# A change to a kernel

A Trainium2 kernel in Tile. Each change is traced through the code before it is run; then its result is given, and at the end why.

## The inputs

From the reference program:

~~~python
D_MODEL = 1024
BATCH = 1
SEQ = 512
DEPTH = 1
HEAD_DIM = 64
N_BRANCHES = 4
BRANCH_WIDTH = D_MODEL // 4
A_HEADS = BRANCH_WIDTH // HEAD_DIM
A_PATTERNS = ((128, 1), (512, 4), (2048, 16))
A_BLOCK = 128
B_HEADS = BRANCH_WIDTH // HEAD_DIM
B_LATENT = D_MODEL // 16
IDX_HEADS = 8
IDX_DIM = 32
TOPK_MAX = 256
TOPK_DIV = 4
Q_BLOCK = 128
C_HEADS = 4
C_KEY_DIM = 32
C_VAL_DIM = BRANCH_WIDTH // C_HEADS
C_GATE_RANK = 16
C_GATE_TAU = 16.0
C_CHUNK = 64
D_HEADS = 4
D_HEAD_SIZE = BRANCH_WIDTH // D_HEADS
D_DECAY_RANK = 16
D_ICLR_RANK = 16
D_GATE_RANK = 32
D_GN_EPS = 64e-5
D_IN_WIDTH = 3 * BRANCH_WIDTH + D_DECAY_RANK + D_ICLR_RANK + D_GATE_RANK
RPB_BUCKETS = 32
RPB_MAX_DIST = 2048
RPB_HEADS = A_HEADS + B_HEADS
MOE_GROUPS = 4
MOE_PER_GROUP = 8
MOE_EXPERTS = MOE_GROUPS * MOE_PER_GROUP
MOE_TOPK = 2
MOE_HIDDEN = 256
DN_ALPHA = (2 * DEPTH) ** 0.25
DN_BETA = (8 * DEPTH) ** -0.25
LN_EPS = 1e-5
IN_WIDTH = sum(w for _, w in IN_SPLITS)
DEPTH_2 = 2
N_BRANCH = 5
def setup_inputs(seed=0):
    out = dict(first_inputs(seed))
    for name, value in second_inputs(seed + 1).items():
        if name != "x":
            out[name + "_2"] = value
    return out
def setup_inputs(seed=0):
    import zlib
    import numpy as np
    out = dict(_drawn_inputs(seed))
    spreads = {}
    factors = {'d_k_k': 63.464,
     'd_gn_b': 8.0,
     'router_g_bias': 3.477,
     'router_e_bias': 4.204,
     'conf_dw_b_2': 10.548,
     'conf_ln_b_2': 18.536,
     'attn_sink_2': 64.0,
     'mem_norm_2': 8.0,
     'hg_lb_logits_2': 7.68,
     'hg_onorm_2': 4.719,
     'conf_ln_g_2': 7.368,
     'rel_bias_2': 4.814}
    for name, (base, spread) in spreads.items():
        noise = np.random.default_rng([zlib.crc32(name.encode()), seed]).standard_normal(out[name].shape)
        drawn = base * np.exp(spread * noise) if base else spread * noise
        out[name] = jnp.asarray(drawn.astype(out[name].dtype))
    for name, factor in factors.items():
        out[name] = (out[name] * factor).astype(out[name].dtype)
    return out
~~~

## The kernel

This version passes the check below. Parts that the changes do not touch are left out, as marked.

~~~python
import math
from contextlib import ExitStack
import numpy as np
import concourse.bass as bass
import concourse.tile as tile
from concourse import mybir
from concourse._compat import with_exitstack
F32 = mybir.dt.float32
F16 = mybir.dt.float16
I32 = mybir.dt.int32
U32 = mybir.dt.uint32
AF = mybir.ActivationFunctionType
# ... lines 13 to 21 left out
RAWB, HLB = 2, 3
MR, MH = 6, 3
# ... lines 24 to 38 left out
def consts():
# ... lines 40 to 51 left out
    m1.append(np.concatenate([incl, strict], 1))
# ... lines 53 to 55 left out
    m1.append(same64 & incl)
# ... lines 57 to 91 left out
for _name, _w in (("mem", 8), ("dw", 62), ("dwb", 2), ("lng", 2), ("lnb", 2), ("sc", 6), ("on", 1), ("lb", 8)):
# ... lines 93 to 95 left out
def pack(inp):
# ... lines 97 to 118 left out
    def put(name, a):
        p[:a.shape[0], P1[name][0]:P1[name][0] + a.shape[1]] = a
# ... lines 121 to 158 left out
    wm = g("w_mem_kv_2")
    f["wm2"] = wm.reshape(2, 8, 128, 2, 256).transpose(0, 3, 2, 1, 4).reshape(2, 2, 128, 2048)
    f["mem"] = g("mem_2")[0].reshape(2, 128, 1024).transpose(1, 0, 2)
    p2 = np.zeros((2, 128, P2_W), np.float32)
    for l in range(2):
        def put2(name, a):
            p2[l, :, P2[name][0]:P2[name][1]] = a
        put2("mem", vec2(g("mem_norm_2")[l]))
# ... lines 167 to 171 left out
        put2("on", np.tile(g("hg_onorm_2")[l], 2)[:, None])
# ... lines 173 to 180 left out
class Kern:
    def __init__(self, ctx, tc, I, O, dbg):
        self.ctx, self.tc, self.I, self.O, self.dbg = ctx, tc, I, O, dbg
        nc = self.nc = tc.nc
        self.V, self.A, self.T, self.G, self.S = nc.vector, nc.scalar, nc.tensor, nc.gpsimd, nc.sync
        self.cp = ctx.enter_context(tc.tile_pool(name="cp", bufs=1))
        self.wp = ctx.enter_context(tc.tile_pool(name="wp", bufs=3))
        self.pm = ctx.enter_context(tc.tile_pool(name="pm", bufs=1, space=PSUM))
# ... lines 189 to 192 left out
    def gtile(self, name, tag, shape=(128, 512), dt=F32):
        self.uid += 1
        return self.pg.tile(list(shape), dt, name=f"{name}{self.uid}", tag=tag, bufs=self.GB[tag])
    def open_mid(self):
# ... lines 197 to 199 left out
        self.mr = self.mp_es.enter_context(self.tc.tile_pool(name="mr", bufs=1, reuse_waits="tile"))
        self.mp = self.mp_es.enter_context(self.tc.tile_pool(name="mp", bufs=1, reuse_waits="tile"))
    def sec(self, name):
        if self.dbg is not None and "_sec" in self.dbg:
            self.dbg["_sec"].append((self.nc.next_id(), name))
# ... lines 205 to 212 left out
        bufs = bufs or {"mm": 2, "mx": 2, "pd": 3, "o": 1}[tag]
        return self.pm.tile([128, 512], F32, tag=tag, name=f"{tag}{self.uid}", bufs=bufs)
    def unit(self, src, n=2048, pool=None, rb=None, hb=None, hpool=None, gp=None, rtag="raw"):
        self.uid += 1
        pool, hpool = pool or self.wp, hpool or self.wp
        raw = pool.tile([128, 2048], F32, tag=rtag, name=f"raw{self.uid}", bufs=rb or RAWB)
        self.S.dma_start(raw[:, :n], src)
        hi = hpool.tile([128, 2048], F16, tag="hi", name=f"hi{self.uid}", bufs=hb or HLB)
        lo = hpool.tile([128, 2048], F16, tag="lo", name=f"lo{self.uid}", bufs=hb or HLB)
        if gp:
            with self.tc.issue_after(gp["A"].ins):
                self.A.activation(hi[:, :n], raw[:, :n], AF.Copy, scale=WS)
                r = self.A.activation(raw[:, :n], raw[:, :n], AF.Copy, scale=WS)
            gp["A"] = r
            with self.tc.issue_after(gp["G"].ins):
                self.G.tensor_tensor(lo[:, :n], raw[:, :n], hi[:, :n], op=OP.subtract)
        else:
            self.A.activation(hi[:, :n], raw[:, :n], AF.Copy, scale=WS)
            self.V.scalar_tensor_tensor(lo[:, :n], raw[:, :n], WS, hi[:, :n], op0=OP.mult, op1=OP.subtract)
        return hi, lo
    def unit8(self, src, **kw):
        hi, lo = self.unit(src, **kw)
# ... lines 235 to 240 left out
    def pipeline(self, jobs, front, mid, back):
        prev = None
        for job in [*jobs, None]:
            s, t = [], []
            for hh in range(2):
                if job:
                    s.append(front(*job, hh))
                if prev:
                    t.append(mid(*prev[0], hh, prev[1][hh]))
# ... lines 250 to 261 left out
    def split(self, hi, lo, src, s):
        r = self.A.activation(hi, src, AF.Copy, scale=s)
        self.V.scalar_tensor_tensor(lo, src, s, hi, op0=OP.mult, op1=OP.subtract)
# ... lines 265 to 276 left out
def phase1(K):
    tc, nc, I = K.tc, K.nc, K.I
    V, A, T, G, S = K.V, K.A, K.T, K.G, K.S
# ... lines 280 to 283 left out
    TB = {"d": 12, "zl": 2, "M": 2, "mk": 2, "ds": 8, "X1": 6, "XX": 2, "Z": 2, "st": 2, "RA": 1,
          "pa": 6, "v": 1, "pb": 5, "s": 3, "pt": 2, "w": 4, "sm": 8, "m8": 2, "bias": 2}
    def big(name, shape, dt=F32):
        return pp.tile(list(shape), dt, name=name, tag=name, bufs=1)
    def tt(name, tag, shape=(128, 512), dt=F32):
        if tag in K.GB:
            return K.gtile(name, tag, shape, dt)
        K.uid += 1
        return pp.tile(list(shape), dt, name=f"{name}{K.uid}", tag=tag, bufs=TB[tag])
    v3 = lambda t: t.rearrange("p (c t) -> p c t", t=128)
    c8 = lambda t: t.rearrange("p (c t) -> p c t", t=64)
    def evac(q, dst, s=SC, eng="A"):
        if eng == "A":
            A.activation(dst, q, AF.Copy, scale=s)
# ... lines 298 to 301 left out
    w0 = [K.wp.tile([128, 2048], F16, tag=t, name=f"w0{t}", bufs=HLB) for t in ("hi", "lo")]
    w0r = K.wp.tile([128, 2048], F32, tag="raw", name="w0r", bufs=RAWB)
    x0r = K.wp.tile([128, 2048], F32, tag="raw", name="x0r", bufs=RAWB)
# ... lines 305 to 330 left out
    P = lambda n, a=0, b=None: p1[:, P1[n][0] + a:(P1[n][1] if b is None else P1[n][0] + b)]
# ... lines 332 to 352 left out
        q = K.ps("mm")
# ... lines 354 to 356 left out
        q = K.ps("mm")
# ... lines 358 to 363 left out
    def shift(q, mcol, name, tag):
        z = tt(name, tag)
        A.activation(z, q, AF.Copy, scale=ms[:, 7 + mcol:8 + mcol])
# ... lines 367 to 374 left out
        if K.dbg and name in K.dbg:
# ... lines 376 to 379 left out
    def proj_d0():
        qs = [K.ps("mm") for _ in range(2)]
        for k in range(8):
            for j, q in enumerate(qs):
                for i, (a, b) in enumerate(((0, 0), (0, 1), (1, 0))):
# ... lines 385 to 390 left out
        A.activation(ik, q, AF.Copy, scale=SC * XS)
# ... lines 392 to 402 left out
    def mixer_d(j):
# ... lines 404 to 410 left out
        A.activation(lw, q, AF.Tanh, scale=0.5, bias=hp[:, j:j + 1])
# ... lines 412 to 421 left out
        A.activation(rn, rn, AF.Exp, scale=-0.5)
        V.tensor_tensor(kk, kk, rn, op=OP.mult)
# ... lines 424 to 426 left out
        A.activation(a, q, AF.Tanh, scale=0.5, bias=hp[:, 2 + j:3 + j])
        V.tensor_scalar(a, a, 0.5, 0.5, op0=OP.mult, op1=OP.add)
# ... lines 429 to 436 left out
        V.tensor_tensor(ea, c, lw, op=OP.subtract)
        A.activation(ea, ea, AF.Exp)
        A.activation(en, c, AF.Exp, scale=-1.0)
# ... lines 440 to 443 left out
        V.tensor_tensor(B, kk, a, op=OP.mult)
        V.tensor_tensor(B, B, en, op=OP.mult)
# ... lines 446 to 450 left out
        V.tensor_tensor(kp, kp, k, op=OP.mult)
        Kh = en
        V.tensor_tensor(Kh, kp, en, op=OP.mult)
# ... lines 454 to 464 left out
        bc = lambda t: t[:, None, :].to_broadcast([t.shape[0], 4, 64])
# ... lines 466 to 470 left out
        for h in range(2):
# ... lines 472 to 480 left out
            M.append(m)
# ... lines 482 to 486 left out
            Xm.append(v4(tt("X", "X1", (128, 256))))
            XT.append(v4(tt("XT", "X1", (128, 256))))
# ... lines 489 to 497 left out
        def kv_part(h):
            b = slice(64 * h, 64 * h + 64)
            qz = K.ps("pd")
            for cc in range(4):
                q = K.ps("pd")
                T.matmul(q[:, 0:256], v3(Kh)[b, cc], RA[b, cc].rearrange("p a t -> p (a t)"), start=True, stop=True)
                mk = tt("mk", "mk", (128, 256))
                V.tensor_tensor(mk, q[:, 0:256], dmask, op=OP.mult)
                T.matmul(qz[:, 256 + 64 * cc:320 + 64 * cc], mk[:, 0:128], VT[:, cc, b], start=True, stop=True)
                T.matmul(qz[:, 64 * cc:64 * cc + 64], mk[:, 128:256], VT[:, cc, b], start=True, stop=True)
            Z.append(tt("Z", "Z", (128, 256)))
# ... lines 509 to 526 left out
        for l in range(1, 6):
            Pm = []
            for h in range(2):
                q = K.ps("pd")
                blocks(q, lambda i, f: M[h][f, i, 128 + f.start:128 + f.stop], Xm[h])
                Pm.append(v4(tt("Pm", "X1", (128, 256))))
# ... lines 533 to 541 left out
        for h in range(2):
            x = tt("XF", "XX")
            XF.append(x)
            G.memset(v3(x)[64:128, :, 0:64], 0.0)
            for f in half:
                A.activation(v3(x)[f, :, f], XT[h][f], AF.Copy)
# ... lines 548 to 572 left out
        for cc in range(4):
            U = v3(U0)[:, cc]
            if state is not None:
# ... lines 576 to 578 left out
            if cc < 3:
# ... lines 580 to 583 left out
                if state is None:
# ... lines 585 to 589 left out
            if state is not None:
                T.matmul(q[:, 0:128], RA[:, cc, 0], state, start=True, stop=False)
            for h in range(2):
                b = slice(64 * h, 64 * h + 64)
                T.matmul(q[:, b], M[h][:, cc, 0:128], U[:, b], start=state is None and h == 0, stop=h == 1)
# ... lines 595 to 603 left out
        A.activation(ys, Y, AF.Square, scale=0.125)
# ... lines 605 to 608 left out
        V.tensor_tensor(Y3, Y3, rb(0), op=OP.mult)
        V.tensor_tensor(y8(ys), VT.rearrange("p c (h d) -> p (c h) d", d=64), b8(bon), op=OP.mult)
        V.tensor_tensor(v3(ys), v3(ys), rb(256), op=OP.add)
        V.tensor_tensor(Y, Y, ys, op=OP.add)
# ... lines 613 to 619 left out
        V.tensor_tensor(ys, q, g, op=OP.mult)
        out_y(3, j, ys, f"yd{j}")
    skew = K.dp.tile([8, 128, 640], F32, name="skew")
    def rel_tables():
        tmp = K.wp.tile([128, 2048], F32, tag="raw", name="reltmp", bufs=RAWB)
# ... lines 625 to 633 left out
    def bias_tile(h):
        t = tt("bias", "bias")
        src = skew[h]
        S.dma_start(t, bass.AP(tensor=src.tensor, offset=src.offset + 127, ap=[[639, 128], [1, 512]]))
        return t
    def attend(q_of, k_of, v_of, bias_h, extra, fin):
        st = {}
        def front(j, i, h):
# ... lines 642 to 651 left out
            if extra[i] is not None:
# ... lines 653 to 675 left out
        K.pipeline([(j, i) for j in range(2) for i in range(4)], front, mid, back)
    def qs_of(w, name, tag):
        out = []
        for j in range(2):
            q = ctile(w, j)
            for h in range(2):
                out.append(tt(name, tag, (128, 2, 512), F16))
                K.stack_q(out[-1], q, h, SC * XS)
        return out
    def proj_a():
# ... lines 686 to 688 left out
        for j in range(2):
            q = ctile(w, j)
            t, z = tt("ak", "pa", (128, 2, 512), F16), tt("akz", "s", (128, 512), F16)
            for h in range(2):
                K.stack_k(t[:, h], z, q, h, SC * XS)
                ks.append(t[:, h])
# ... lines 695 to 703 left out
    def mem_rms():
        t = K.wp.tile([128, 2048], F32, tag="raw", name="memraw", bufs=RAWB)
        S.dma_start(t, I["mem"].rearrange("p a n -> p (a n)"))
        for a in range(2):
            junk = tt("junk", "gt", (128, 1024), F16)
            A.activation(junk, t[:, 1024 * a:1024 * a + 1024], AF.Square, scale=1.0 / 32, accum_out=K.memr[:, a:a + 1])
        K.rstd(K.memr, K.memr, 1e-6)
    Bm = {}
    iqd = K.dp.tile([2, 128, 2, 512], F16, name="iqd")
    def proj_b():
        w = K.unit8(I["w1"][4])
        Bm["iq"] = []
        for j in range(2):
# ... lines 717 to 720 left out
            for hh in range(2):
# ... lines 722 to 724 left out
                Bm["iq"].append(t)
        hi, lo = K.unit(I["w1s"], 576)
# ... lines 727 to 744 left out
        A.activation(kc, q, AF.Copy, scale=XS)
# ... lines 746 to 748 left out
    def index_b():
        ck, iq, ik = Bm["ck"], Bm["iq"], D["ik"]
        neg = Bm["neg"] = [None]
        for i in range(1, 4):
# ... lines 753 to 767 left out
            for _ in range(16):
# ... lines 769 to 772 left out
            neg.append(acc)
# ... lines 774 to 786 left out
    def proj_c():
# ... lines 788 to 796 left out
        for j in range(2):
# ... lines 798 to 801 left out
            og.append(t)
# ... lines 803 to 810 left out
        A.activation(e, e, AF.Exp, scale=-1.0)
        A.activation(e, e, AF.Ln, bias=1.0)
        V.scalar_tensor_tensor(z, z, 0.0, e, op0=OP.min, op1=OP.subtract)
        cum = e
        V.tensor_tensor_scan(cum, rst[:, 0], z, 0.0, op0=OP.mult, op1=OP.add)
        A.activation(z, cum, AF.Exp, scale=1.0 / 16)
# ... lines 817 to 819 left out
        V.tensor_tensor(cq, cq, z, op=OP.mult)
        A.activation(z, cum, AF.Exp, scale=-1.0 / 16)
        V.tensor_tensor(z, z, ck, op=OP.mult)
# ... lines 823 to 825 left out
        A.activation(kd, kd, AF.Exp, scale=1.0 / 16)
        V.tensor_tensor(kd, kd, ck, op=OP.mult)
# ... lines 828 to 874 left out
    def merge(n):
        hi, lo = K.unit(I["wb1"][n])
        wb = (hi.rearrange("p (k n) -> p k n", k=2), lo.rearrange("p (k n) -> p k n", k=2))
        for u in range(4):
            w = K.unit8(I["w1"][12 + 4 * n + u])
            for j in range(2):
                mt = 2 * u + j
# ... lines 882 to 884 left out
                q = K.ps("mm" if n == 0 else "pd")
                K.mm3(q, wb, slice(128 * mt, 128 * mt + 128), (yh[n], yl[n]), slice(0, 512), 2)
                if merged[mt] is None:
                    merged[mt] = tt("mg", "mg")
                    V.scalar_tensor_tensor(merged[mt], g, 1.0, q, op0=OP.add, op1=OP.mult)
                else:
                    V.scalar_tensor_tensor(g, g, 1.0, q, op0=OP.add, op1=OP.mult)
                    G.tensor_tensor(merged[mt], merged[mt], g, op=OP.add)
    def step(name, f, *a, hi=0):
        K.sec(name)
        if hi:
            with tc.high_priority(offset=hi):
# ... lines 897 to 903 left out
    step("memr", mem_rms)
# ... lines 905 to 918 left out
    K.sec("out1")
    mh, ml = [K.mp.tile([128, 8, 512], F16, tag="xe", name=n, bufs=2) for n in ("mh", "ml")]
    for mt in range(8):
        K.split(mh[:, mt], ml[:, mt], merged[mt], 0.5 / WS)
        if K.dbg and "merged" in K.dbg:
            t = tt("dbg", "gt")
            V.tensor_scalar(t, merged[mt], 0.5 / (WS * YS), None, op0=OP.mult)
            K.dump_at("merged", t, mt)
# ... lines 927 to 932 left out
def layer_out(K, ws, x, fin, late=None):
    qs = {}
    late = late or (lambda m: None)
    for m, half in ((0, 0), (1, 0), (0, 1), (1, 1), (2, 0), (2, 1), (3, 0), (3, 1)):
        q = qs[m, half] = K.ps("pd" if half else "mm")
        for i in range(2):
            K.mm3(q[:, 256 * i:256 * i + 256], ws[2 * half + i], slice(0, 256), x, slice(128 * m, 128 * m + 128), 8,
# ... lines 940 to 946 left out
    V = K.V
# ... lines 948 to 951 left out
def ln_apply(K, z, sm, g, b, eng=None):
    V = K.V
    if eng is None:
# ... lines 955 to 958 left out
    K.A.activation(z, z, AF.Identity, scale=sm[:, 14:15], bias=sm[:, 15:16])
    V.tensor_tensor(z, z, g, op=OP.mult)
    eng.tensor_tensor(z, z, b, op=OP.add)
def to_chan(K, hl, m, src, diag=None):
    for d in range(0, 8, 4):
        q = K.ps()
        for i in range(4):
            o, x = q[:, 128 * i:128 * i + 128], src[:, 128 * (d + i):128 * (d + i) + 128]
            if diag is None:
# ... lines 968 to 973 left out
def ln_params(K, i, ts):
    src = K.I["ln1"].rearrange("o (g i n) -> o g i n", g=2, i=2)
    for g, t in enumerate(ts):
        K.S.dma_start(t, src[:, g, i].to_broadcast([128, 1024]))
    return ts
def moe(K):
    ctx, tc, nc, I = K.ctx, K.tc, K.nc, K.I
    V, A, T, G, S = K.V, K.A, K.T, K.G, K.S
    xres, mp = K.xres, K.mp
    SC = 1.0 / (WS * XS)
    def big(name, shape, dt=F32, tag=None, bufs=1):
        K.uid += 1
        return mp.tile(list(shape), dt, name=f"{name}{K.uid}", tag=tag or name, bufs=bufs)
    K.sec("router")
    us = big("us", [128, 128], F16)
    S.dma_start(us, I["us"])
    on = big("on", [128, 128], F16)
# ... lines 991 to 1001 left out
    xth = [K.gtile("xth", "mg", (128, 1024), F16) for _ in range(4)]
    xtl = [K.gtile("xtl", "mg", (128, 1024), F16) for _ in range(4)]
# ... lines 1004 to 1006 left out
    K.sec("out1")
    ws = [K.unit8(I["wo1"][u], hpool=mp if u == 0 else None, hb=MH if u == 0 else None) for u in range(4)]
    lnp = ln_params(K, 0, [K.gtile("lnp", "yy", (128, 1024)) for _ in range(2)])
# ... lines 1010 to 1012 left out
    def fin(m, qs):
        x = xres[:, m]
        for i, q in enumerate(qs):
# ... lines 1016 to 1020 left out
    def late(m):
        x = xres[:, m]
        xc = [K.gtile("xc", "gt", (128, 8, 128), F16) for _ in range(2)]
# ... lines 1024 to 1028 left out
        A.activation(x, x, AF.Copy, scale=ALPHA)
    layer_out(K, ws, K.cur, fin, late)
    K.sec("router")
# ... lines 1032 to 1044 left out
    V.tensor_tensor(t4, i4(4), b4(gf, 4), op=OP.is_equal)
# ... lines 1046 to 1062 left out
    V.tensor_tensor(ohs, oh[0], oh[1], op=OP.add)
    q = K.ps()
    for m in range(4):
        for mm in range(m):
            T.matmul(q[:, 32 * m:32 * m + 32], on, ohs[:, mm], start=mm == 0, stop=False)
        T.matmul(q[:, 32 * m:32 * m + 32], us, ohs[:, m], start=m == 0, stop=True)
    for mm in range(4):
# ... lines 1070 to 1074 left out
        V.tensor_tensor(lw, oh[k], rk, op=OP.mult)
# ... lines 1076 to 1086 left out
    def gather(OH, xe, cs):
        n = cs.stop - cs.start
        nd = 512 // n
        for d in range(0, 8, nd):
            for a, xt in enumerate((xth, xtl)):
# ... lines 1092 to 1097 left out
                if a == 0:
                    A.activation(dst, src, AF.Copy)
# ... lines 1100 to 1107 left out
    V.tensor_scalar(idx, sl, 2047.0, None, op0=OP.min)
# ... lines 1109 to 1112 left out
    V.tensor_reduce(pt, t5, axis=AX.X, op=OP.add)
# ... lines 1114 to 1122 left out
    K.sec("moe")
# ... lines 1124 to 1126 left out
    def munit(src):
# ... lines 1128 to 1130 left out
        if 0 <= e < 2:
            raw = dict(pool=K.ap, rb=1, rtag=("ah", "al")[e])
        else:
            r = (i + 2 if e < 0 else i) % (MR + RAWB)
            raw = dict(pool=K.mr, rb=MR) if r < MR else dict(pool=K.wp, rb=RAWB)
        part = dict(hpool=K.wp, hb=HLB) if i % (MH + HLB) < HLB else dict(hpool=mp, hb=MH)
        return K.unit(src, gp=marks if i in GP else None, **raw, **part)
    def up(e0, pr, xe):
        q = K.ps("mm")
        for s in range(2):
            w = [r3(munit(I["mgu"][e0 + i, s]), 8) for i in range(2)]
            for k in range(8):
                for n, (a, b) in enumerate(((0, 0), (0, 1), (1, 0))):
# ... lines 1144 to 1152 left out
    def down(e0, h):
# ... lines 1154 to 1160 left out
        for half in range(2):
            hs = slice(512 * half, 512 * half + 512)
            q = K.ps("pd")
            for k in range(2):
                for n, (a, b) in enumerate(((0, 0), (0, 1), (1, 0))):
# ... lines 1166 to 1168 left out
            A.activation(ye[:, hs], q, AF.Copy, scale=1.0 / (WS * YS))
# ... lines 1170 to 1187 left out
    K.moe_out = ysl, idx, wt
def moe_dense(K, mp, over, oh, wt, xt):
    tc, nc, I = K.tc, K.nc, K.I
    V, A, T, G, S = K.V, K.A, K.T, K.G, K.S
# ... lines 1192 to 1195 left out
    gmd = K.dp.tile([32, 128, 4], F32, name="gmd")
    g2 = lambda k: oh[k].rearrange("p m e -> p e m")
    w2 = lambda k: wt[:, k][:, None, :].to_broadcast([128, 32, 4])
    V.tensor_tensor(gm, g2(0), w2(0), op=OP.mult)
    V.tensor_tensor(gt, g2(1), w2(1), op=OP.mult)
    V.tensor_tensor(gm, gm, gt, op=OP.add)
    S.dma_start(gmd.rearrange("e p m -> p e m"), gm)
    tile8 = lambda name, dt: mp.tile([128, 8192 // mybir.dt.size(dt)], dt, name=name, tag="xe", bufs=2)
    def unit(src, name):
        raw = tile8(f"{name}r", F32)
        S.dma_start(raw, src)
        hl = tile8(f"{name}s", F16)
        K.split(hl[:, 0:2048], hl[:, 2048:4096], raw, WS)
        return hl[:, 0:2048], hl[:, 2048:4096]
    rv = nc.values_load(over[0:1, 0:1], min_val=0, max_val=512)
    with tc.If(rv > 64):
        V.memset(wt, 0.0)
        i16 = mp.tile([128, 128], F16, name="i16")
        V.tensor_copy(i16, K.ident)
        xc = K.act()
        for a in range(2):
            for k in range(8):
                q = K.ps()
                for m in range(4):
                    T.matmul(q[:, 128 * m:128 * m + 128], xt[a][m][:, 128 * k:128 * k + 128], i16, start=True, stop=True)
                A.activation(xc[a][:, k], q, AF.Copy)
        with tc.For_i(0, 32, 1) as e:
            gc = mp.tile([128, 4], F32, name="dgc")
            S.dma_start(gc, gmd[bass.ds(e, 1)].rearrange("e p m -> p (e m)"))
            V.tensor_scalar(gc, gc, 1.0 / (WS * YS), None, op0=OP.mult)
            qs = []
            for s in range(2):
                w = unit(I["mgu"][bass.ds(e, 1), s].rearrange("e p n -> p (e n)"), f"dgu{s}")
                w = tuple(t.rearrange("p (k n) -> p k n", k=8) for t in w)
                for j in range(2):
                    q = K.ps("pd" if s else "mx")
                    K.mm3(q, w, slice(128 * j, 128 * j + 128), xc, slice(0, 512), 8)
                    qs.append(q)
            t = K.gtile("dh", "yy", (128, 2, 2, 512), F16)
            hh, hl = t[:, 0], t[:, 1]
            for j in range(2):
                h = K.gtile("dh", "gt")
                A.activation(h, qs[j], AF.Tanh, scale=0.5 * SC)
                V.scalar_tensor_tensor(h, h, 1.0, qs[j], op0=OP.add, op1=OP.mult)
                V.scalar_tensor_tensor(h, h, 0.5 * SC * SC, qs[2 + j], op0=OP.mult, op1=OP.mult)
                K.split(hh[:, j], hl[:, j], h, YS)
            wd = unit(I["mdn"][bass.ds(e, 1)].rearrange("e p n -> p (e n)"), "ddn")
            wd = tuple(t.rearrange("p (k n) -> p k n", k=2) for t in wd)
            for m in range(4):
                for half in range(2):
                    hs = slice(512 * half, 512 * half + 512)
                    q = K.ps("pd")
                    K.mm3(q, wd, hs, (hh, hl), slice(128 * m, 128 * m + 128), 2, stat_w=False)
                    V.scalar_tensor_tensor(xres[:, m, hs], q, gc[:, m:m + 1], xres[:, m, hs], op0=OP.mult, op1=OP.add)
def phase2(K):
    tc, nc, I = K.tc, K.nc, K.I
    V, A, T, G, S = K.V, K.A, K.T, K.G, K.S
    pc = K.ctx.enter_context(tc.tile_pool(name="pc", bufs=1, reuse_waits="tile"))
    cur = [pc]
    ident, bones = K.ident, K.bones
    xres = K.xres
    SC = 1.0 / (WS * XS)
    def big(name, shape, dt=F32, tag=None, bufs=1, pool=None):
        K.uid += 1
        return (pool or cur[0]).tile(list(shape), dt, name=f"{name}{K.uid}", tag=tag or name, bufs=bufs)
    TB = {"hp": 8, "hw": 10, "hs": 4, "s4": 6, "c": 6, "ct": 2, "up": 3, "yh": 3, "yl": 3, "y0": 2, "gt": 3, "mg": 4, "sm": 12,
          "os": 4, "os2": 4}
    KE = G
    def tt(name, tag, shape=(128, 512), dt=F32):
        return big(name, shape, dt, tag, TB[tag])
    v3 = lambda t: t.rearrange("p (c t) -> p c t", t=128)
    c8 = lambda t: t.rearrange("p (c t) -> p c t", t=64)
    K.sec("p2init")
    rst = big("rst", [128, 512], F16)
    V.memset(rst, 1.0)
    V.memset(c8(rst)[:, :, 0:1], 0.0)
    onesf = big("onesf", [128, 128])
    V.memset(onesf, 1.0)
    def evac(q, dst, s=SC, eng="A"):
        if eng == "A":
            A.activation(dst, q, AF.Copy, scale=s)
# ... lines 1277 to 1293 stand in the diff
            for a in range(2):
                T.transpose(q[:, 128 * a:128 * a + 128], mt[a][d // 4][:, 128 * (d % 4):128 * (d % 4) + 128], ident)
            A.activation(mT[d // 2][:, d % 2], q[:, 0:256], AF.Copy, scale=prm[l]["mem"][:, d:d + 1])
        out = []
        for u in range(2):
            w = ws[u]
            S.dma_start(w, I["wm2"][l, u].rearrange("p (k n) -> p k n", k=8))
            q = K.ps("mm")
            for a in range(2):
                c = slice(128 * a, 128 * a + 128)
                for k in range(8):
                    m = mT[k // 2][:, k % 2]
                    x, y = (m[:, c], w[:, k]) if u else (w[:, k, c], m)
                    T.matmul(q[:, 256 * a:256 * a + 256], x, y, start=k == 0, stop=k == 7)
            if u:
                t = big("mkv", [128, 2, 256], tag="mkv1", pool=pc)
                evac(q, t.rearrange("p a n -> p (a n)"), 1.0)
            else:
                t = big("mkv", [128, 2, 2, 256], F16, tag="mkv0", pool=pc)
                z = tile2("mkz", (128, 2, 256), F16)
                for a in range(2):
                    for hh in range(2):
# ... lines 1316 to 1322 stand in the diff
        d = {n: t[:, a:b] for n, (a, b) in P2.items()}
        x = big("p2x", [128, 128], tag=f"p2x{l}")
        V.tensor_scalar(x[:, 8:16], d["mem"], XS, None, op0=OP.mult)
        d["memx"] = x[:, 8:16]
        V.tensor_scalar(x[:, 16:78], d["dw"], 0.5 * SC, None, op0=OP.mult)
        d["dwx"] = x[:, 16:78]
        V.tensor_scalar(x[:, 78:79], d["on"], 0.5 * SC, None, op0=OP.mult)
        d["onx"] = x[:, 78:79]
        if l == 1:
            lb = d["lb"]
            mx, e0, e1, li = x[:, 80:84], x[:, 84:88], x[:, 88:92], x[:, 92:96]
            V.tensor_tensor(mx, lb[:, 0:4], lb[:, 4:8], op=OP.max)
            V.tensor_tensor(e0, lb[:, 0:4], mx, op=OP.subtract)
            V.tensor_tensor(e1, lb[:, 4:8], mx, op=OP.subtract)
            A.activation(x[:, 84:92], x[:, 84:92], AF.Exp)
            V.tensor_tensor(e0, e0, e1, op=OP.add)
            V.reciprocal(e0, e0)
            V.tensor_tensor(e1, e1, e0, op=OP.mult)
            V.tensor_scalar(li, e1, -1.0, 1.0, op0=OP.mult, op1=OP.add)
            d["lb1"], d["lb1i"] = e1, li
        d["sink"] = big("sink", [128, 8], tag=f"sink{l}")
        S.dma_start(d["sink"][:, 0:4], I["sink"][l].to_broadcast([128, 4]))
        V.tensor_scalar(d["sink"][:, 4:8], d["sink"][:, 0:4], -1.0, None, op0=OP.mult)
        prm.append(d)
    def row(src):
        K.uid += 1
        t = cur[0].tile([128, 1024], F32, name=f"row{K.uid}", tag="row", bufs=2)
        S.dma_start(t, src.to_broadcast([128, 1024]))
        return t
    def pre_norm(l, m, hl, pre):
        x = xres[:, m]
        s = tt("pns", "os2", (128, 4))
        junk = tt("junk", "gt", (128, 1024), F16)
        A.activation(junk, x, AF.Square, scale=1.0 / 32, accum_out=s[:, 0:1])
        K.rstd(s[:, 1:2], s[:, 0:1], 1e-6)
        hn = big("hn", [128, 1024], tag="mg", bufs=TB["mg"] if l else 2)
        if l:
            V.scalar_tensor_tensor(hn, x, s[:, 1:2], pre, op0=OP.mult, op1=OP.mult)
            to_chan(K, hl, m, hn)
        else:
            G.tensor_tensor(hn, x, pre, op=OP.mult)
            d = big("dr", [128, 128], tag="dr", bufs=2)
            A.activation(d, ident, AF.Copy, scale=s[:, 1:2])
            to_chan(K, hl, m, hn, d)
    skew = K.dp.tile([4, 128, 512], F32, name="skew2")
    def rel_tables():
        tmp = K.wp.tile([128, 2048], F32, tag="raw", name="reltmp2", bufs=RAWB)
        oh, radd, rel = tmp[0:32, 0:512], tmp[0:4, 512:1024], tmp[0:4, 1024:1536]
        S.dma_start(oh, I["oh"][:, 640:1152])
        S.dma_start(radd, I["rel_add2"])
        S.dma_start(tmp[0:32, 1536:1540], I["rel2"])
        q = K.ps()
        T.matmul(q[0:4], tmp[0:32, 1536:1540], oh, start=True, stop=True)
        V.tensor_tensor(rel, q[0:4], radd, op=OP.add)
        S.dma_start(skew, rel[:, None, :].to_broadcast([4, 128, 512]))
    def combine(ygs, lnp, pre):
        ysl, idx, wt = K.moe_out
        X = K.act()
        def gather(m):
            for k in range(2):
                G.indirect_dma_start(out=ygs[m, k], out_offset=None, in_=ysl,
                                     in_offset=bass.IndirectOffsetOnAxis(ap=idx[:, k, m:m + 1], axis=0))
        sms = [tt("lns", "os", (128, 16)) for _ in range(4)]
        def stats(m):
            x = xres[:, m]
            for k in range(2):
                V.scalar_tensor_tensor(x, ygs[m, k], wt[:, k, m:m + 1], x, op0=OP.mult, op1=OP.add)
            s = sms[m]
            junk = tt("junk", "gt", (128, 1024), F16)
            A.activation(junk, x, AF.Copy, scale=-1.0 / 1024, accum_out=s[:, 0:1])
            A.activation(junk, x, AF.Square, bias=s[:, 0:1], accum_out=s[:, 1:2])
            V.tensor_scalar(s[:, 12:13], s[:, 0:1], -1.0, None, op0=OP.mult)
            V.tensor_scalar(s[:, 13:14], s[:, 1:2], 1.0 / 1024, None, op0=OP.mult)
            K.rstd(s[:, 14:15], s[:, 13:14], 1e-5)
        def apply(m):
            ln_apply(K, xres[:, m], sms[m], lnp[:, 0], lnp[:, 1], None)
            K.dump_at("x2", xres[:, m], m)
        def pre_n(m):
            pre_norm(0, m, X, pre)
        for m in range(4):
            gather(m)
        for f, m in ((stats, 0), (apply, 0), (stats, 1), (pre_n, 0), (apply, 1), (stats, 2), (pre_n, 1), (apply, 2),
                     (stats, 3), (pre_n, 2), (apply, 3), (pre_n, 3)):
            f(m)
        return X
    with (tc.tile_pool(name="cb", bufs=1, side="right", reuse_waits="tile") as cb,
          tc.tile_pool(name="mk", bufs=1, reuse_waits="tile") as mk,
          tc.tile_pool(name="mc", bufs=1, reuse_waits="tile") as mc):
        cur[0] = mc
        lnp = mk.tile([128, 2, 1024], F32, name="lnp")
        pre = mk.tile([128, 1024], F32, name="pre0")
        ygs = {(m, k): cb.tile([128, 1024], F32, name=f"yg{m}{k}") for m in range(4) for k in range(2)}
        K.sec("combine")
        def spread(dst, src):
            S.dma_start(dst[0:1], src)
            for i in range(0, dst.shape[1], 512):
                q = K.ps("pd")
                T.matmul(q, onesf[0:1], dst[0:1, i:i + 512], start=True, stop=True)
                A.activation(dst[:, i:i + 512], q, AF.Copy)
        ln = I["ln1"].rearrange("o (g i n) -> o g i n", g=2, i=2)
        for g in range(2):
            spread(lnp[:, g], ln[:, g, 1])
        spread(pre, I["pre"][0])
        with tc.high_priority(offset=100000):
            X = combine(ygs, lnp, pre)
        K.sec("memkv0")
# ... lines 1429 to 1434 stand in the diff
    def layer(l, X):
        p2 = prm[l]
        W = I["w2"]
        def ctile(w, j):
            q = K.ps("mm")
            K.mm3(q, w, slice(128 * j, 128 * j + 128), X, slice(0, 512), 8)
            return q
        ready = {}
        def unit(u):
            return ready.pop(u, None) or K.unit8(W[l, u])
        def ahead(*us):
            for u in us:
                ready[u] = K.unit8(W[l, u])
        def csbuf(u, name, tag, s=SC):
            w = unit(u)
            out = []
            for j in range(2):
                t = tt(name, tag)
                evac(ctile(w, j), t, s)
                out.append(t)
            return out
        def silu_tile(q, name, tag):
            t = tt(name, tag)
            A.activation(t, q, AF.Tanh, scale=0.5 * SC)
            V.scalar_tensor_tensor(t, t, 1.0, q, op0=OP.add, op1=OP.mult)
            return t
        def silu2(u, name, tag):
            w = unit(u)
            return [silu_tile(ctile(w, j), name, tag) for j in range(2)]
        yh, yl = {}, {}
        def ytile(n):
            yh[n] = tt("yh", "yh" if n else "y0", shape=(128, 2, 512), dt=F16)
            yl[n] = tt("yl", "yl" if n else "y0", shape=(128, 2, 512), dt=F16)
        def out_y(n, j, src, s):
            K.split(yh[n][:, j], yl[n][:, j], src, s * YS)
            if K.dbg and f"y{l}_{n}_{j}" in K.dbg:
                t = tt("dbg", "gt")
                V.tensor_scalar(t, src, s, None, op0=OP.mult)
                K.dump(f"y{l}_{n}_{j}", t)
        H = {}
        def proj_h(j):
            w = unit(3 * j)
            if j == 0:
                qs = [K.ps("mm"), K.ps("mm")]
                for t in (slice(0, 384), slice(384, 512)):
                    for i in range(2):
                        K.mm3(qs[i][:, t], w, slice(128 * i, 128 * i + 128), X, t, 8)
            for d in (1, 0):
                q = ctile(w, 1 - d) if j else qs[1 - d]
                g, t = tt("hg", "hp"), tt("hf", "hp")
                V.tensor_scalar(g, q, SC, -80.0, op0=OP.mult, op1=OP.max)
                A.activation(g, g, AF.Exp, scale=-1.0)
                A.activation(g, g, AF.Ln, bias=1.0)
                A.activation(t, g, AF.Exp, scale=-1.0)
                if l == 0:
                    V.tensor_scalar(g, g, -1.0, None, op0=OP.mult)
                else:
                    c = 2 * d + j
                    V.tensor_scalar(t, t, p2["lb1i"][:, c:c + 1], p2["lb1"][:, c:c + 1], op0=OP.mult, op1=OP.add)
                    A.activation(g, t, AF.Ln)
                V.tensor_scalar(t, t, -1.0, 1.0, op0=OP.mult, op1=OP.add)
                H["g", d], H["k", d] = g, t
            w = unit(1 + 3 * j)
            H["q"] = tt("hq", "hp")
            evac(ctile(w, 0), H["q"])
            H["z"] = silu_tile(ctile(w, 1), "hz", "hp")
            if j == 0:
                w = unit(2)
                iT = H["i"] = big("iT", [128, 4, 256])
                for m in range(4):
                    q = K.ps("mm")
                    K.mm3(q[:, 0:256], w, slice(0, 256), X, slice(128 * m, 128 * m + 128), 8, stat_w=False)
                    evac(q[:, 0:256], iT[:, m])
        def mixer_h(j):
            if j == 0:
                ytile(0)
            kf, kb, gf, gb, qq, sz, iT = H["k", 0], H["k", 1], H["g", 0], H["g", 1], H["q"], H["z"], H["i"]
            a, e = gf, tt("he", "hw")
            V.tensor_tensor_scan(a, rst, gf, 0.0, op0=OP.mult, op1=OP.add)
            G.memset(e[:, 0:1], 0.0)
            V.tensor_tensor_scan(e[:, 1:512], gb[:, 0:511], rst[:, 1:512], 0.0, op0=OP.add, op1=OP.mult)
            sm = tt("hs", "hs", shape=(128, 2, 8))
            V.tensor_copy(sm[:, 0], c8(a)[:, :, 63])
            V.tensor_tensor(sm[:, 1], c8(e)[:, :, 63], c8(gb)[:, :, 63], op=OP.add)
            dec = tt("hd", "hs", shape=(128, 2, 8))
            A.activation(dec, sm, AF.Exp)
            sc = tt("sc", "hw").rearrange("p (h c t) -> p h c t", h=2, t=64)
            KK = tt("KK", "hw")
# ... lines 1523 to 1532 left out
            for h, q in enumerate(scores(KK, qq)):
                V.tensor_tensor(sc[:, h], q, m24(6), op=OP.mult)
            for lv in range(6):
                hw = 1 << lv
                nb = 512 // (2 * hw)
                hv = lambda t: t.rearrange("p (n two h) -> p n two h", two=2, h=hw)
                QQ, KK = tt("QQ", "hw"), tt("KK", "hw")
                am = hv(a)[:, :, 0, hw - 1:hw].to_broadcast([128, nb, hw])
                em = hv(e)[:, :, 1, 0:1].to_broadcast([128, nb, hw])
# ... lines 1542 to 1550 left out
                for h, q in enumerate(scores(KK, QQ)):
                    V.copy_predicated(sc[:, h], m24(lv).bitcast(I32), q)
            y, ss = tt("hy", "hw"), tt("hss", "hw")
# ... lines 1554 to 1564 left out
            KF, KB = tt("KF", "hw"), tt("KB", "hw")
# ... lines 1566 to 1570 left out
            QF, QB = tt("QF", "hw"), tt("QB", "hw")
# ... lines 1572 to 1577 left out
            for d, kk in enumerate((KF, KB)):
# ... lines 1579 to 1590 left out
                st = tt("hS", "hw")
                s8 = c8(st)
                order = list(range(8)) if d == 0 else list(range(7, -1, -1))
# ... lines 1594 to 1596 left out
                SS.append(s8)
            o = K.ps("pd")
            for c in range(8):
                parts = [(SS[0], QF)] * (c > 0) + [(SS[1], QB)] * (c < 7)
                for i, (S2, Q2) in enumerate(parts):
# ... lines 1602 to 1615 left out
        def proj_conf():
# ... lines 1617 to 1619 left out
            for j in range(2):
                q = ctile(w, j)
                t = tt("cb", "ct")
                A.activation(t, q, AF.Tanh, scale=0.5 * SC)
                u = tt("cu", "up", shape=(128, 544))
# ... lines 1625 to 1627 left out
                us.append(u)
            Cf["z"] = silu2(7, "cz", "c")
        def conformer():
            ytile(1)
            cs = []
            for j in range(2):
# ... lines 1634 to 1640 left out
                cs.append(c)
# ... lines 1642 to 1664 left out
        def shortconv():
# ... lines 1666 to 1669 left out
            for j in range(2):
                q = ctile(w, j)
                u = tt("su", "up", shape=(128, 544))
# ... lines 1673 to 1680 left out
                cs.append(c)
# ... lines 1682 to 1689 left out
        def proj_win():
# ... lines 1691 to 1699 left out
            z = tt("akz", "hw", (128, 512), F16)
# ... lines 1701 to 1705 left out
                q = K.ps("mm")
# ... lines 1707 to 1709 left out
        def window():
# ... lines 1711 to 1713 left out
            def front(j, i, hh):
                h = 2 * j + hh
                if i == 0:
                    bt = st["b", hh] = tt("wb", "hw")
                    src = skew[h]
                    S.dma_start(bt[:, 0:384], bass.AP(tensor=src.tensor, offset=src.offset + 127, ap=[[511, 128], [1, 384]]))
# ... lines 1720 to 1727 left out
                s = tt("s", "hw")[:, 0:nk]
                V.scalar_tensor_tensor(s, q[:, 0:nk], 0.125 / (XS * XS), bt[:, x0:x0 + nk], op0=OP.mult, op1=OP.add)
                sm = tt("sm", "sm", shape=(128, 4))
# ... lines 1731 to 1738 left out
            def mid(j, i, hh, s):
# ... lines 1740 to 1743 left out
                pt = tt("pt", "hw")
# ... lines 1745 to 1762 left out
        def proj_mem():
            w = unit(15)
            Mm["q"] = []
            for j in range(2):
                q = ctile(w, j)
                for hh in range(2):
                    t = tt("mq", "s4", (128, 2, 512), F16)
                    K.stack_q(t, q, hh, SC * XS)
                    Mm["q"].append(t)
            Mm["z"] = silu2(16, "mz", "s4")
        def memattn():
            ytile(4)
            mq, sz = Mm["q"], Mm["z"]
            kt, vt = kvs[l]
            MS = 0.125 / (XS * XS)
            st = {}
            def front(j, i2, hh):
# ... lines 1780 to 1785 left out
                sm = tt("sm", "sm", shape=(128, 6))
                V.tensor_reduce(sm[:, 0:2], q.rearrange("p (a n) -> p a n", a=2), axis=AX.X, op=OP.max)
                V.tensor_scalar(sm[:, 0:2], sm[:, 0:2], -MS, None, op0=OP.mult)
                s = tt("s", "hw")
# ... lines 1790 to 1797 left out
            def mid(j, i2, hh, s):
# ... lines 1799 to 1802 left out
                pt = tt("pt", "hw")
# ... lines 1804 to 1819 left out
        def merge(n):
            hi, lo = K.unit(I["wb2"][l, n])
            wb = (hi.rearrange("p (k n) -> p k n", k=2), lo.rearrange("p (k n) -> p k n", k=2))
            for u in range(4):
                w = K.unit8(I["wg2"][l, n, u])
                for j in range(2):
                    mt = 2 * u + j
                    q = ctile(w, j)
                    g = tt("g", "gt")
                    A.activation(g, q, AF.Tanh, scale=0.5 * SC)
                    q = K.ps("mx" if n == 2 else "pd")
                    K.mm3(q, wb, slice(128 * mt, 128 * mt + 128), (yh[n], yl[n]), slice(0, 512), 2)
                    if merged[mt] is None:
                        if j == 0:
                            mg = tt("mg", "mg", (128, 1024))
                        merged[mt] = mg[:, 512 * j:512 * j + 512]
                        V.scalar_tensor_tensor(merged[mt], g, 1.0, q, op0=OP.add, op1=OP.mult)
                    else:
                        V.scalar_tensor_tensor(g, g, 1.0, q, op0=OP.add, op1=OP.mult)
                        G.tensor_tensor(merged[mt], merged[mt], g, op=OP.add)
        def step(name, f, *a, hi=0):
            K.sec(f"{name}{l}")
            if hi:
                with tc.high_priority(offset=hi):
                    return f(*a)
            return f(*a)
        HI = 100000
        if l == 0:
            step("rel", rel_tables)
        step("proj_h0", proj_h, 0)
        step("sc", ahead, 9, 10, hi=HI)
        step("mix_h0", mixer_h, 0)
        step("sc", shortconv)
        step("proj_cf", proj_conf)
        step("proj_h1", proj_h, 1)
        step("mix_h1", mixer_h, 1)
        step("mg_sc", merge, 2)
        step("conf", conformer)
        step("proj_mem", proj_mem)
        step("proj_win", proj_win)
        step("mem", memattn, hi=HI // 2)
        step("win", window, hi=HI // 2)
        step("mg_cf", merge, 1)
        step("mg_hg", merge, 0)
        step("mg_mem", merge, 4)
        step("mg_win", merge, 3)
        K.sec(f"out2{l}")
        hl = [tt("mhl", "hp", (128, 2, 512), F16) for _ in range(8)]
        for mt in range(8):
            K.split(hl[mt][:, 0], hl[mt][:, 1], merged[mt], 0.5 / WS)
        mparts = tuple(Parts(lambda k, t, a=a: hl[k][:, a, t]) for a in range(2))
        raw = K.wp.tile([128, 2048], F32, tag="raw", name=f"rawo{l}", bufs=RAWB)
        S.dma_start(raw, I["wo2"][l, 0])
        w4 = [[tt("uo", "s4", (128, 4, 256), F16) for _ in range(2)] for _ in range(2)]
        for i in range(2):
            f = lambda t: t.rearrange("p k n -> p (k n)")
            K.split(f(w4[0][i]), f(w4[1][i]), raw[:, 1024 * i:1024 * i + 1024], WS)
        ws = [tuple(Parts(lambda k, n, a=a: w4[a][k // 4][:, k % 4, n]) for a in range(2))]
        ws += [K.unit8(I["wo2"][l, u]) for u in range(1, 4)]
        post = row(I["post"][l])
        if l == 0:
            pre = row(I["pre"][1])
            X = K.act()
        CO = 1.0 / (WS * YS)
        def fin(m, qs):
            s = tt("osm", "os", (128, 4))
            x = xres[:, m]
            for i in range(2):
                junk = tt("junk", "gt", (128, 512), F16)
                A.activation(junk, qs[i], AF.Square, scale=CO / 32, accum_out=s[:, i:i + 1])
            V.tensor_tensor(s[:, 2:3], s[:, 0:1], s[:, 1:2], op=OP.add)
            K.rstd(s[:, 3:4], s[:, 2:3], 1e-6)
            z = tt("z", "mg", (128, 1024))
            for i in range(2):
                n = slice(512 * i, 512 * i + 512)
                V.scalar_tensor_tensor(z[:, n], qs[i], s[:, 3:4], post[:, n], op0=OP.mult, op1=OP.mult)
                V.scalar_tensor_tensor(x[:, n], z[:, n], CO, x[:, n], op0=OP.mult, op1=OP.add)
            K.dump_at(f"x{l + 3}", x, m)
            if l == 1:
                S.dma_start(K.O["out"][128 * m:128 * m + 128], x)
            else:
                pre_norm(l + 1, m, X, pre)
# ... lines 1902 to 1910 stand in the diff
        K.S.dma_start(getattr(K, n), K.I[n])
def setup(K):
    V, cp = K.V, K.cp
    K.ident = cp.tile([128, 128], F32, name="ident")
    K.bones = cp.tile([128, 128], F32, name="bones")
    K.head2 = cp.tile([128, 2], F32, name="head2")
    K.memr = cp.tile([128, 2], F32, name="memr")
    mhalf = cp.tile([128, 8], F32, name="mhalf")
    V.memset(mhalf, -0.5)
    def rstd(out, ms, eps):
        K.G.tensor_scalar(out, ms, eps, None, op0=OP.add)
        return K.G.tensor_tensor(out, out, mhalf[:, 0:ms.shape[-1]], op=OP.pow)
    K.rstd = rstd
@with_exitstack
def tile_all(ctx, tc, I, O, dbg=None):
    K = Kern(ctx, tc, I, O, dbg)
    setup(K)
    with tc.tile_pool(name="pg", bufs=1, side="right") as K.pg:
        K.cur = phase1(K)
        moe(K)
        K.mp_es.close()
    phase2(K)
def kernel(**inputs):
    import concourse.bacc as _bacc
    from concourse.bass_utils import run_bass_kernel_spmd as _run
    nc = _bacc.Bacc("TRN2", target_bir_lowering=False, num_devices=1)
    arrays, I = {}, {}
    for name, a in pack(inputs).items():
        arrays[f"in_{name}_dram"] = a
        I[name] = nc.dram_tensor(f"in_{name}_dram", a.shape, mybir.dt.from_np(a.dtype), kind="ExternalInput").ap()
    out = nc.dram_tensor("out_0_dram", (512, 1024), F32, kind="ExternalOutput").ap()
    with tile.TileContext(nc, schedule_with_timeline_sim=True) as tc:
        tile_all(tc, I, {"out": out})
    r = _run(nc, [arrays], core_ids=[0])
    return r.results[0]["out_0_dram"].reshape(1, 512, 1024)
~~~

## The check

Each version is built for the chip and then run in the instruction-level simulator with its race detector on. The run must end, and the outputs must be finite and agree with the reference within bounds. A version can fail by a data race, a semaphore race, a deadlock, NaN or inf, wrong values, a read of memory that it has not written, or a refusal by the build. The simulator fills memory that was never written with NaN and refuses most reads of bytes that still belong to an earlier tile. Tile gives a tile its slot at its first write; tiles of one tag take their slots in the order in which the code first writes them, while other ready work may be reordered; a deadlock over slots is found when the kernel is built.

## Change 1, to the kernel above

~~~diff
--- before.py
+++ after.py
@@ -1277,17 +1277,19 @@
         else:
             V.tensor_scalar(dst, q, s, None, op0=OP.mult)
     def mem_kv(l, tile2, wtile, after=None):
-        mt = [[tile2("memt", (128, 512)) for _ in range(2)] for _ in range(2)]
-        ws = [wtile(f"wm{l}{u}") for u in range(2)]
+        mt = memt or [[tile2("memt", (128, 512)) for _ in range(2)] for _ in range(2)]
+        ws = [wtile(f"wm{u}") for u in range(2)]
         if after is not None:
             for t in (*mt[0], *mt[1], *(w[:, 0] for w in ws)):
                 V.tensor_copy(t[:, 0:1], after[:, 0:1])
-        for a in range(2):
-            for i in range(2):
-                S.dma_start(mt[a][i], I["mem"][:, a, 512 * i:512 * i + 512])
-        for a in range(2):
-            for i in range(2):
-                A.activation(mt[a][i], mt[a][i], AF.Copy, scale=K.memr[:, a:a + 1])
+        if not memt:
+            memt.extend(mt)
+            for a in range(2):
+                for i in range(2):
+                    S.dma_start(mt[a][i], I["mem"][:, a, 512 * i:512 * i + 512])
+            for a in range(2):
+                for i in range(2):
+                    A.activation(mt[a][i], mt[a][i], AF.Copy, scale=K.memr[:, a:a + 1])
         mT = [tile2("mT", (128, 2, 256)) for _ in range(4)]
         for d in range(8):
             q = K.ps("pd")
@@ -1316,7 +1318,7 @@
                         K.stack_k(t[:, a, hh], z[:, a], q[:, 256 * a:256 * a + 256], hh, XS)
             out.append(t)
         return out
-    prm, kvs = [], []
+    prm, kvs, memt = [], [], []
     for l in range(2):
         t = big("p2t", [128, P2_W], tag=f"p2t{l}")
         S.dma_start(t, I["p2"][l])
@@ -1429,6 +1431,9 @@
         with tc.high_priority(offset=-600):
             kvs.append(mem_kv(0, lambda name, shape, dt=F32: mk.tile(
                 list(shape), dt, name=name, tag=name, bufs=4), lambda name: mk.tile([128, 8, 256], F32, name=name)))
+        with tc.high_priority(offset=-700):
+            kvs.append(mem_kv(1, lambda name, shape, dt=F32: cb.tile(
+                list(shape), dt, name=name, tag=name, bufs=4), lambda name: cb.tile([128, 8, 256], F32, name=name + "1")))
     cur[0] = K.ctx.enter_context(tc.tile_pool(name="p2", bufs=1, reuse_waits="tile"))
     m2 = big("m2", [128, 7, 64])
     S.dma_start(m2, I["m2"])
@@ -1902,9 +1907,6 @@
         layer_out(K, ws, mparts, fin)
         return X
     X = layer(0, X)
-    K.sec("memkv1")
-    kvs.append(mem_kv(1, lambda name, shape, dt=F32: tt(name, "hw", shape, dt),
-                      lambda name: K.wp.tile([128, 8, 256], F32, tag="raw", name=name, bufs=RAWB)))
     layer(1, X)
 def load_consts(K):
     for n in ("ident", "bones", "head2"):
~~~

### Trace

1. The diff, hunk by hunk.
 - Hunk 1 (`mem_kv`): `mt` comes from an outer list `memt` when that is filled. The weight tiles are renamed from `wm{l}{u}` to `wm{u}`. The `memt` loads and in-place scalings run only when the list is empty.
 - Hunk 2: `memt` joins `prm, kvs` as an empty list.
 - Hunk 3: `mem_kv(1, ...)` is called inside the `cb`/`mk`/`mc` block at priority offset -700. Its `mT`, `mkz` and weights come from `cb`. PSUM tags "pd" and "mm" are used, and the tags "mkv0" and "mkv1" of pool `pc` are written.
 - Hunk 4: the call between `layer(0, X)` and `layer(1, X)` goes, along with its "hw" and "raw" tiles.

2. Hunk 1, the list. Does the closure see `memt` before it exists? `mem_kv` is defined earlier, but it is first called after `prm, kvs, memt = [], [], []` has run, so the name is bound. On the first call `memt or [...]` builds four tiles of 2048 bytes in `mk`, with bufs=4, and `memt.extend(mt)` stores two lists of two tiles. On the second call `mt` is that same list, so `mt[a][d // 4]` indexes correctly. `after` is None in both calls, so its loop does nothing.

3. Who writes the shared `memt` bytes before the second reader? The first call issues the DMA from `I["mem"]` and then `A.activation(mt[a][i], mt[a][i], AF.Copy, scale=K.memr[:, a:a + 1])`. The scaling does not depend on `l`. The layer-specific factor is applied later, in `A.activation(mT[d // 2][:, d % 2], q[:, 0:256], AF.Copy, scale=prm[l]["mem"][:, d:d + 1])`. Skipping the second scaling therefore avoids scaling twice and leaves the right values. The tiles live in `mk`, which is still open at the second call. The reads are tracked accesses of the same tile, so Tile orders them. This closes.

4. Weights and names. In call 0 `wm0` and `wm1` are in `mk`. In call 1 the wtile lambda appends "1", giving `wm01` and `wm11` in `cb`, two separate tiles of 8192 bytes. Each is loaded from `I["wm2"][l, u]` before the matmuls read it. `tile2("mT", ...)` asks for four tiles of 2048 bytes with bufs=4, and `mkz` is taken once. No tile of these tags has to wait for an earlier one. `prm[1]` is filled by the `for l in range(2)` loop before the call. This closes.

5. Space. `cb` held eight `yg` tiles of 4096 bytes, 32 KiB. It gains mT 8 KiB, mkz 4 x 1024 bytes = 4 KiB, and weights 16 KiB, for 60 KiB. `mk` has lnp 8, pre 4, memt 8, mT 8, mkz 4 and weights 16, for 48 KiB. `mc` adds about 15 KiB. That makes about 123 KiB while these pools are open. The later `p2` pool, in the same region, comes from the printed tags to about 122 KiB plus whatever left-out lines take. The other resident pools are partly left out, so the total cannot be formed. A refusal for space stays possible but is not shown.

6. Output tiles of `mem_kv`. The lines are `t = big("mkv", [128, 2, 256], tag="mkv1", pool=pc)` and `t = big("mkv", [128, 2, 2, 256], F16, tag="mkv0", pool=pc)`. `big` defaults to `bufs=1`, and `l` is not in the tag. So `pc` has one slot for "mkv0" and one for "mkv1". Call 0 takes both and `kvs[0]` keeps them. Call 1 asks for the same two slots.

7. When is `kvs[0]` released? Its readers are in layer 0's `memattn`, which does `kt, vt = kvs[l]`. The lines using `kt` and `vt` are left out, but those two are the operands that this attention takes its keys and values from. A release depends on all accessors of a tile. In the passing code call 1 came after `layer(0, X)`, so those readers were already in the program and could finish first. Now the second "mkv0" tile must be written by code that stands before them. Its first write, in `K.stack_k(t[:, a, hh], ...)`, has to wait until layer 0's `memattn` is done.

8. Does this wait only delay call 1, leaving layer 0 free to proceed? PSUM decides. For u=0, call 1 executes `q = K.ps("mm")`, fills 512 columns with matmuls, and `stack_k` reads that q. For u=1 it takes another `K.ps("mm")`, and `evac(q, t..., 1.0)` reads it into "mkv1". The table in `ps` gives `"mm": 2`.
 - Call 0, u=0: q in slot 0, evacuated into the free "mkv0", then released.
 - Call 0, u=1: q in slot 1, evacuated into the free "mkv1", then released.
 - Call 1, u=0: q in slot 0, matmuls run, but the destination "mkv0" is still held by `kvs[0]`. The slot stays occupied.
 - Call 1, u=1: q in slot 1, matmuls run, but the destination "mkv1" is still held. The slot stays occupied.

9. What does layer 0 need? Its first projection, `proj_h(0)`, executes `qs = [K.ps("mm"), K.ps("mm")]`, and `proj_mem` obtains its queries through `ctile`, whose line is `q = K.ps("mm")`. Both mm slots are held by call 1's unread products. The queries are never formed, so `memattn` cannot run, so `kvs[0]` is never released, so call 1 never evacuates. That is a closed cycle.

10. Could priority break it? The offset of -700 lowers call 1, so layer 0's ready work might be favoured. Tiles of one tag, however, are first written in the order in which the code writes them, so call 1's two "mm" tiles precede all of layer 0's "mm" tiles. `high_priority(offset=hi)` on "mem" and on `ahead` does not alter that order. "mkv0" has the same order: `kvs[0]` first, then `kvs[1]`, with one slot. The cycle holds on every schedule.

11. Hunk 4. The removed block's "hw" and "raw" tiles had no other consumer than `mem_kv`, and layer 1 still finds `kvs[1]` by index. The removal does take away the position that made one slot per tag enough.

12. Weighing. Sharing `memt` is sound in values and ordering. The fault is that `kvs[0]` and `kvs[1]` now have to be live together through one slot per tag, while call 1's products block both "mm" banks that layer 0 needs in order to free `kvs[0]`. That is certain on every schedule, and a deadlock over slots is found when the kernel is built. Lack of SBUF space is a lesser possibility, unproved. The forecast is a deadlock.

Verdict before the run: it deadlocks (chance of passing: 3 in 100).

### Result

The version deadlocked.

~~~text
DeadlockException: Deadlock detected!
Tile mkv1248_9893 (needed by I-9895, InstActivation from kernel.py::263) is waiting for a slot of tag 'mkv0' of pool 'pc' (bufs=1); all of that tag's slots are held by mkv1236_9803.
Tile hi1271_10237 (needed by I-10239, InstActivation from kernel.py::230) is waiting for a slot of tag 'hi' of pool 'wp' (bufs=3); all of that tag's slots are held by hi1253_9945, hi1260_10065, hi1265_10126.
Tile mm1254_9949 (needed by I-9951, InstMatmult from kernel.py::275) is waiting for a slot of tag 'mm' of pool 'pm' (bufs=2); all of that tag's slots are held by mm1247_9876, mm1249_9908.
Tile mkv1250_9925 (needed by I-9926, InstActivation from kernel.py::1276) is waiting for a slot of tag 'mkv1' of pool 'pc' (bufs=1); all of that tag's slots are held by mkv1238_9835.
Tile raw1334_10727 (needed by I-10728, InstDMACopy from kernel.py::219) is waiting for a slot of tag 'raw' of pool 'wp' (bufs=2); all of that tag's slots are held by raw1271_10235, raw1272_10241.
If the tiles on a line above must be live at the same time, raise bufs= for their tag or give some of them another tag.
  line 1944, in kernel: with tile.TileContext(nc, schedule_with_timeline_sim=True) as tc:
~~~

## Trying a fix

Steps 6 to 9 found this fault. Tags mkv0 and mkv1 of pool pc, bufs=1, are held by mkv1236 and mkv1238 while mkv1248 and mkv1250 wait; mm1247 and mm1249 stay unread, stopping mm1254. Both layers' outputs need slots together, which bufs=2 on both tags supplies.

~~~diff
--- before.py
+++ after.py
@@ -1309,8 +1309,8 @@
                     T.matmul(q[:, 256 * a:256 * a + 256], x, y, start=k == 0, stop=k == 7)
             if u:
-                t = big("mkv", [128, 2, 256], tag="mkv1", pool=pc)
+                t = big("mkv", [128, 2, 256], tag="mkv1", bufs=2, pool=pc)
                 evac(q, t.rearrange("p a n -> p (a n)"), 1.0)
             else:
-                t = big("mkv", [128, 2, 2, 256], F16, tag="mkv0", pool=pc)
+                t = big("mkv", [128, 2, 2, 256], F16, tag="mkv0", bufs=2, pool=pc)
                 z = tile2("mkz", (128, 2, 256), F16)
                 for a in range(2):
~~~

With two slots per tag, call 1 writes its outputs without waiting for layer 0's memattn, so both mm tiles are read and released and the projections get their banks. The waits on hi and raw follow from that block and should end with it. Each tag grows by 2048 bytes per partition, 4 KiB in pool pc for all of phase 2. That may exceed SBUF, whose total rests on left-out lines; this is the main risk. Chance of passing: 69 in 100.

The patched version passed the check.

The run confirms the cause and the forecast: with a second slot on both tags the version builds and agrees with the reference (the patched version was not run on a chip). The patch cures the fault and adds no ordering. It keeps the early call and the shared `memt`, and gives up 4 KiB per partition in `pc`. Putting `l` in both tags would give the same two slots. Neither `bufs=2` was tested alone.

## Why change 1 failed

Tiles that are live together need a slot each. `big` defaults to `bufs=1`, and neither `tag="mkv0", pool=pc` nor `tag="mkv1", pool=pc` contains `l`, so both calls of `mem_kv` share one slot per tag. Before the change the second call stood after `layer(0, X)`, whose `memattn` reads `kvs[0]`, so the first pair's readers came ahead of the second pair's writers.

On a chip. The build stops while the instructions are being ordered, so no program exists and nothing reaches a chip.

The trace in hindsight. The forecast was right, and steps 6 to 9 decided it. The message shows the holders of the "mkv0", "mkv1" and "mm" slots, and the passing run of the patched version bears out that the other waits followed from them.

Step 8's numbering of the "mm" slots is illustrative; only the two holders are confirmed. Steps 7 and 8 rest partly on left-out lines, the reads of `kt` and `vt` and the body of `stack_k`. "On every schedule" in step 10 follows from the stated order of first writes within a tag, not from the one build shown.

Step 5 recounts correctly at 60 and 48 KiB, and left open a refusal for space. The patched version settles that: it keeps those tiles, adds 4 KiB in `pc`, and is still built. It also passes with the shared `memt` unchanged, in line with steps 3 and 4.

To carry over. When a call that fills a tag is moved ahead of the readers of that tag's earlier tiles, check whether the tag has a slot for each tile then live. Where it has not, the writer waits for those readers, and that wait is a deadlock if it keeps occupied any slot, in PSUM or in SBUF, that the readers need first.
